# A change to a kernel

A Trainium2 kernel in raw Bass. Each change is traced through the code before it is run; then its result is given, and at the end why.

## The inputs

From the reference program:

~~~python
D_MODEL = 1024
BATCH = 1
SEQ = 128
DEPTH = 1
DEC_BATCH = 1
DEC_SEQ = 1024
PAST_LEN = 128
GRID_W = 64
RWKV_HEADS = 8
RWKV_HEAD_DIM = 64
RWKV_WIDTH = RWKV_HEADS * RWKV_HEAD_DIM
DECAY_LORA = 64
ICLR_LORA = 64
GATE_LORA = 128
N_DIRS = 2
FOURIER_GROUPS = 4
FOURIER_GROUP_DIM = 128
FOURIER_WIDTH = FOURIER_GROUPS * FOURIER_GROUP_DIM
N_BRANCHES = 2
D_FF = 2816
N_MOD = 9
NORM_EPS = 1e-6
GN_EPS = 64e-5
OFF_WD = 3 * RWKV_WIDTH
OFF_AD = OFF_WD + N_DIRS * DECAY_LORA
OFF_GD = OFF_AD + N_DIRS * ICLR_LORA
OFF_F = OFF_GD + GATE_LORA
OFF_GATE = OFF_F + FOURIER_WIDTH
PROJ_W = OFF_GATE + N_BRANCHES * D_MODEL
kernel_name = "hybrid_rwkv7_fnet_macaron_diffusion_step"
_drawn_inputs = setup_inputs
def setup_inputs(seed: int = 0) -> dict:
    key = jax.random.key(seed)
    ks = iter(jax.random.split(key, 40))
    nrm = lambda shape, s: jax.random.normal(next(ks), shape, jnp.float32) * s
    L, D = DEPTH, D_MODEL
    st_shape = (DEC_BATCH, DEPTH, RWKV_HEADS, RWKV_HEAD_DIM, RWKV_HEAD_DIM)
    conv = nrm((L, 3, 3 * RWKV_WIDTH), 0.2)
    conv = conv.at[:, 1].add(1.0)
    return {
        "x_prompt": nrm((BATCH, SEQ, D), 1.0),
        "x_sample": nrm((DEC_BATCH, DEC_SEQ, D), 1.0),
        "state_rwkv_fwd": nrm(st_shape, 0.5),
        "state_rwkv_bwd": nrm(st_shape, 0.5),
        "c": nrm((DEC_BATCH, D), 1.0),
        "c_ctx": nrm((D,), 1.0),
        "ada_w": nrm((L, D, N_MOD * D), 0.5 * D ** -0.5),
        "ada_b": nrm((L, N_MOD * D), 0.01),
        "norm_w": 1.0 + nrm((L, 3, D), 0.02),
        "ffn1_w13": nrm((L, D, 2 * D_FF), D ** -0.5),
        "ffn1_w2": nrm((L, D_FF, D), D_FF ** -0.5),
        "ffn2_w13": nrm((L, D, 2 * D_FF), D ** -0.5),
        "ffn2_w2": nrm((L, D_FF, D), D_FF ** -0.5),
        "w_in": nrm((L, D, PROJ_W), D ** -0.5),
        "gate_b": nrm((L, N_BRANCHES, D), 0.1),
        "conv_rkv": conv,
        "w0": nrm((L, N_DIRS, RWKV_WIDTH), 2.0) - 2.0,
        "w_up": nrm((L, N_DIRS, DECAY_LORA, RWKV_WIDTH), 0.5 * DECAY_LORA ** -0.5),
        "a0": nrm((L, N_DIRS, RWKV_WIDTH), 0.5),
        "a_up": nrm((L, N_DIRS, ICLR_LORA, RWKV_WIDTH), 0.5 * ICLR_LORA ** -0.5),
        "g_up": nrm((L, GATE_LORA, RWKV_WIDTH), GATE_LORA ** -0.5),
        "k_k": 0.85 + nrm((L, RWKV_WIDTH), 0.1),
        "k_a": 1.0 + nrm((L, RWKV_WIDTH), 0.1),
        "r_k": nrm((L, RWKV_HEADS, RWKV_HEAD_DIM), 0.1),
        "lnx_w": 1.0 + nrm((L, RWKV_WIDTH), 0.02),
        "lnx_b": nrm((L, RWKV_WIDTH), 0.02),
        "w_o_rwkv": nrm((L, RWKV_WIDTH, D), RWKV_WIDTH ** -0.5),
        "w_fourier": nrm((L, FOURIER_WIDTH, D), FOURIER_WIDTH ** -0.5),
        "w_out": nrm((L, D, D), D ** -0.5),
        "final_norm": 1.0 + nrm((D,), 0.02),
    }
def setup_inputs(seed=0):
    import zlib
    import numpy as np
    out = dict(_drawn_inputs(seed))
    spreads = {}
    factors = {'state_rwkv_fwd': 8.0,
     'state_rwkv_bwd': 8.0,
     'gate_b': 7.455,
     'lnx_w': 8.0,
     'lnx_b': 8.0,
     'final_norm': 2.932}
    for name, (base, spread) in spreads.items():
        noise = np.random.default_rng([zlib.crc32(name.encode()), seed]).standard_normal(out[name].shape)
        drawn = base * np.exp(spread * noise) if base else spread * noise
        out[name] = __import__('jax').numpy.asarray(drawn.astype(out[name].dtype))
    for name, factor in factors.items():
        out[name] = (out[name] * factor).astype(out[name].dtype)
    return out
~~~

## The kernel

This version passes the check below. Parts that the changes do not touch are left out, as marked.

~~~python
from contextlib import ExitStack, contextmanager
import numpy as np
import concourse.bass as bass
from concourse import mybir
ALU = mybir.AluOpType
ACT = mybir.ActivationFunctionType
F32 = mybir.dt.float32
F32R = mybir.dt.float32r
P = 128
D = 1024
KT = D // P
T_CTX = 128
T_LAT = 1024
T = T_CTX + T_LAT
CH = 384
NC = T // CH
F_TILES = 2816 // P
HEADS, HD = 8, 64
W = HEADS * HD
CT = W // P
# ... lines 21 to 29 left out
J_END = 35
# ... lines 31 to 34 left out
for _name, _n in (("ada_b", 72), ("norm_w", 24), ("final_norm", 8), ("gate_b", 16), ("conv", 36),
                  ("w0", 8), ("a0", 8), ("k_k", 4), ("k_a", 4), ("r_k", 4), ("lnx_w", 4),
# ... lines 37 to 42 left out
class Kit:
    def __init__(self, nc, ctx, dram):
# ... lines 45 to 50 left out
        self.gate = self.resident("gate", [P, 3, KT, 2])
        self.ones = self.resident("ones", [P, P])
        self.eps = self.resident("eps", [P, 2])
# ... lines 54 to 56 left out
    def sem(self, name):
        s = self.nc.alloc_semaphore(name)
        self.stage_sems.append(s)
        return s
# ... lines 61 to 66 left out
    def col(self, name, i=0, n=1):
        a = PACK[name][0]
        return self.vec[:, a + i:a + i + n]
# ... lines 70 to 76 left out
def run(nc, parts):
    with nc.Block() as block:
        @block.sync
        def _(sp):
            for part in parts:
                part.sync(sp)
        @block.scalar
        def _(act):
            for part in parts:
                part.scalar(act)
        @block.vector
        def _(dve):
            for part in parts:
                part.vector(dve)
        @block.gpsimd
        def _(pool):
            for part in parts:
                part.gpsimd(pool)
        @block.tensor
        def _(pe):
            for part in parts:
                part.tensor(pe)
class Roots:
    SQ = 3
    def __init__(self, kit, ctx, tag, prev, banks, n_inv):
        self.kit, self.nc, self.prev, self.banks, self.n_inv = kit, kit.nc, prev, banks, n_inv
        buf = lambda name, shape: ctx.enter_context(kit.nc.sbuf_tensor(f"{name}_{tag}", shape, F32))
        self.sq = buf("square", [P, 2, self.SQ, CH])
# ... lines 105 to 114 left out
    def square(self, eng, owner, c, i):
# ... lines 116 to 136 left out
    def root(self, act, c):
        act.wait_ge(self.stat_done, KT * (c + 1))
        self.nc.scalar.activation(self.inv[:, c % self.n_inv], self.kit.banks[self.banks[c]][:, 0:CH], ACT.Sqrt,
                                  scale=1.0 / D, bias=self.kit.eps[:, 0:1]).then_inc(self.rms_ready, 1)
# ... lines 141 to 145 left out
class Following(Roots):
# ... lines 147 to 150 left out
        buf = lambda name, shape: ctx.enter_context(kit.nc.sbuf_tensor(f"{name}_n{n}", shape, F32))
# ... lines 152 to 160 left out
    def affine(self, c, k, cond):
# ... lines 162 to 216 left out
    def high(self, act, m):
        c, k = divmod(m, KT)
        act.wait_ge(self.xn_ready, m + 1)
        for cond, a, b in segments(c):
            scale, shift = self.affine(c, k, cond)
# ... lines 222 to 224 left out
        if m % 2 == 0:
            self.full_free(act, m)
            for cond, a, b in segments(c):
                scale, shift = self.affine(c, k, cond)
# ... lines 229 to 231 left out
    def scalar(self, act, first_high):
        for i in range(4):
            self.square(act, 0, 0, i)
        act.wait_ge(self.prev.g_ready, self.prev.pairs * 6)
        first_high()
        self.root(act, 0)
        for i in range(3):
            self.square(act, 0, 1, i)
        for m in range(3):
            self.high(act, m)
        self.square(act, 0, 1, 3)
        for m in range(3, 6):
            self.high(act, m)
        self.root(act, 1)
        self.square(act, 0, 2, 0)
        self.square(act, 0, 2, 1)
        self.high(act, 6)
        self.square(act, 0, 2, 2)
        self.high(act, 7)
        self.square(act, 0, 2, 3)
        for m in range(KT, NC * KT):
            if m == KT + 3:
                act.wait_ge(self.xn_ready, KT)
                self.root(act, 2)
            self.high(act, m)
    def odd_full(self, pool, m):
# ... lines 258 to 260 left out
        for cond, a, b in segments(c):
            ins = self.nc.gpsimd.tensor_scalar(self.full[m % DEEP][:, a:b], self.xn[m % DEEP][:, a:b],
                                               *self.affine(c, k, cond), ALU.mult, ALU.add)
        ins.then_inc(self.full_ready[1], 1)
    def pool(self, pool):
        for i in range(4):
            self.square(pool, 1, 0, i)
        for i in range(3):
            self.square(pool, 1, 1, i)
        for m in range(NC * KT):
# ... lines 271 to 274 left out
            if m == 1:
                self.square(pool, 1, 1, 3)
            if m in (3, 5, 6, 7):
                self.square(pool, 1, 2, (3, 5, 6, 7).index(m))
    def tensor(self, pe):
        self.stats(pe, 2)
class Opening:
# ... lines 282 to 288 left out
    def __init__(self, kit, ctx, scratch, tag):
        nc = kit.nc
        self.nc = nc
        with ExitStack() as before:
            self.first = before.enter_context(nc.sbuf_tensor("ada_first", [P, 2, 4, 2, D], F32))
# ... lines 294 to 298 left out
        self.kit, self.n, self.h_hi, self.h_lo = kit, 0, h_hi, h_lo
        buf = lambda name, shape: scratch.enter_context(nc.sbuf_tensor(f"{name}_n0", shape, F32))
        self.sq = buf("square", [P, 3, 2, CH])
# ... lines 302 to 316 left out
        self.S = {q: kit.sem(q) for q in names}
# ... lines 318 to 335 left out
        kit = self.kit
# ... lines 337 to 412 left out
    def scalar(self, act, split_weights):
        nc, kit, S = self.nc, self.kit, self.S
# ... lines 415 to 421 left out
        def root(c):
            act.wait_ge(self.stat_done, KT * (c + 1))
            nc.scalar.activation(self.inv[:, c], kit.banks[4 + c][:, 0:CH], ACT.Sqrt, scale=1.0 / D,
                                 bias=kit.eps[:, 0:1]).then_inc(self.rms_ready, 1)
# ... lines 426 to 428 left out
        for c in range(NC):
            root(c)
# ... lines 431 to 443 left out
    def pool(self, pool):
        nc, kit, S = self.nc, self.kit, self.S
        nc.gpsimd.memset(self.cs[:], 0.0).then_inc(S["cond_cleared"], 1)
        nc.gpsimd.memset(kit.ones[:], 1.0).then_inc(S["ones_ready"], 1)
        nc.gpsimd.memset(kit.eps[:, 0:1], NORM_EPS).then_inc(S["ones_ready"], 1)
        nc.gpsimd.memset(kit.eps[:, 1:2], GN_EPS).then_inc(S["ones_ready"], 1)
# ... lines 450 to 479 left out
        S = self.S
# ... lines 481 to 502 left out
        nc, kit = self.nc, self.kit
# ... lines 504 to 508 left out
    def gates(self, n, ready):
        kit = self.kit
        self.nc.vector.tensor_scalar(kit.gate[:, n], kit.mod[:, 3 * n + 2], 1.0 if n == 1 else 0.5, None, ALU.mult)\
# ... lines 512 to 525 left out
        nc, kit, S = self.nc, self.kit, self.S
# ... lines 527 to 556 left out
def hidden_stage(kit, tag, tiles, ku, w_up, w_down, norm, moving, combine, gate, prev=None, after=None):
# ... lines 558 to 571 left out
    part = Part()
    part.tiles, part.pairs, part.up_done, part.x_added, part.g_ready, part.w_ready = \
        tiles, pairs, up_done, x_added, g_ready, w_ready
    with ExitStack() as ctx:
        buf = lambda name, shape, dt=F32: ctx.enter_context(nc.sbuf_tensor(f"{name}_{tag}", shape, dt))
# ... lines 577 to 638 left out
        def scalar(act):
            def high(q, f, slot, pair, first):
# ... lines 641 to 647 left out
            def step(i, par, c, early, last):
# ... lines 649 to 658 left out
                for q, ahead in SPLITS[par, c]:
                    if not (last and par + ahead == 2):
                        high(q, i * 2 + (par + ahead), (par + ahead) % 2, i, early and par + ahead < 2)
            def first_weights():
                for q in "ab":
                    high(q, 0, 0, 0, True)
# ... lines 665 to 687 left out
        def vector(dve):
            def add_to_x(i, c, d):
                dve.wait_ge(down_done, i * 24 + (c * 8 + d + 1))
                for cond, a, b in segments(c):
                    xs = kit.x[:, d, c * CH + a:c * CH + b]
                    ins = nc.vector.scalar_tensor_tensor(xs, kit.banks[4 + d % 4][:, a:b],
                                                         kit.gate[:, gate, d, cond:cond + 1], xs,
# ... lines 695 to 745 left out
            part.follow.beside_vector(dve, lambda c, d: add_to_x(pairs - 1, c, d))
# ... lines 747 to 764 left out
        def tensor(pe):
# ... lines 766 to 791 left out
            def down(i, c, first=False, stats=None):
# ... lines 793 to 795 left out
                for d in range(KT):
# ... lines 797 to 804 left out
                    if d == 3 and stats is not None:
                        part.follow.stats(pe, stats)
# ... lines 807 to 830 left out
    part.engines(sync, scalar, vector, gpsimd, tensor)
    if prev:
        prev.follow = norm_part
    return part
# ... lines 835 to 846 left out
def ffn(kit, tag, n, w13, w2, prev=None):
# ... lines 848 to 855 left out
class Constants:
    def __init__(self, kit, ctx):
        self.squares = ctx.enter_context(kit.nc.sbuf_tensor("squares", [P, 2, P], F32))
        self.ident, self.pair_ones = self.squares[:, 0], self.squares[:, 1]
# ... lines 860 to 864 left out
def projection(kit, mix, x_saved, cst, kd_sum, streams, v_back, g_last, prev):
# ... lines 866 to 876 left out
    S = {q: kit.sem("wo_" + q) for q in names}
# ... lines 878 to 883 left out
    part = lambda c: slice(c * CH, (c + 1) * CH)
# ... lines 885 to 891 left out
    with ExitStack() as ctx:
        buf = lambda name, shape, dt=F32: ctx.enter_context(nc.sbuf_tensor(name, shape, dt))
# ... lines 894 to 910 left out
        def sync(sp):
# ... lines 912 to 915 left out
            for dst, src in ((cst.squares, "squares"), (lora_w, "lora_up")):
# ... lines 917 to 919 left out
            def load_keys(kc):
# ... lines 921 to 923 left out
                sp.dma_start(kk[:, kc % 2], mix[CT + kc]).then_inc(kk_in[kc % 2], 16)
# ... lines 925 to 931 left out
            for p in range(J_END):
# ... lines 933 to 936 left out
                if conv_index(p) is not None:
                    sp.wait_ge(conv_done, conv_index(p) + 1)
                    sp.dma_start(mix[j][:, 0:T_CTX], row[:, par, 1:T_CTX + 1]).then_inc(row_stored[par], 16)
                    sp.dma_start(mix[j][:, T_CTX:T], row[:, par, T_CTX + 3:T + 3]).then_inc(row_stored[par], 16)
                else:
# ... lines 942 to 948 left out
                    sp.dma_start(mix[j], row[:, par, 0:T]).then_inc(row_stored[par], 16)
# ... lines 950 to 953 left out
                if p == 3:
                    rows_stored(2)
                    for m in range(2):
                        for d in range(2):
                            sp.dma_start(lora[LORA * m:LORA * (m + 1), d], mix[J_WD + m][LORA * d:LORA * (d + 1)])\
# ... lines 959 to 965 left out
                if w == 0:
# ... lines 967 to 972 left out
                    sp.dma_start(k_row, mix[CT + ct]).then_inc(S["k_in"], 16)
                    if ct + 1 < CT:
                        load_keys(ct + 1)
                if w == 3:
# ... lines 977 to 982 left out
                    sp.dma_start(r_row, mix[ct]).then_inc(S["r_in"], 16)
# ... lines 984 to 991 left out
        def scalar(act):
            def high(p, first=False):
# ... lines 994 to 997 left out
            def first_weights():
                high(0, True)
                high(1, True)
            norm.scalar(act, first_weights)
            def learning(ct, d, c):
# ... lines 1003 to 1006 left out
                for m, (dst, name, ready) in enumerate(((rates[:, d], "w0", "lam_ready"), (learn[:, d], "a0", "a_ready"))):
                    act.wait_ge(S["lora_done"], 2 * n + m + 1)
                    src, bias = bank[6 + m], kit.col(name, d * CT + ct)
                    if d == 0:
                        ins = nc.scalar.activation(dst[:, part(c)], src[:, 0:CH], ACT.Sigmoid, bias=bias)
# ... lines 1012 to 1019 left out
            def kept(ct, d):
                act.wait_ge(S["a_ready"], 6 * ct + (3 if d else 6))
                nc.scalar.activation(keep[:, d], learn[:, d], ACT.Identity, scale=kit.col("k_a", ct),
                                     bias=cst.one_minus_ka[:, ct:ct + 1]).then_inc(S["tka_ready"], 1)
# ... lines 1024 to 1032 left out
            def square(kc):
# ... lines 1034 to 1037 left out
            def root(kc, c):
                act.wait_ge(S["kk_summed"], kc * NC + c + 1)
                nc.scalar.activation(sq[:, part(c)], bank[6 + c % 2][:, 0:CH], ACT.Sqrt).then_inc(S["kk_rooted"], 1)
            for p in range(J_END):
# ... lines 1042 to 1047 left out
                for c in range(NC):
# ... lines 1049 to 1057 left out
                    elif j in (J_WD, J_AD, J_GD):
                        func = {J_WD: ACT.Tanh, J_AD: ACT.Copy, J_GD: ACT.Sigmoid}[j]
                        ins = nc.scalar.activation(row[:, par, part(c)], src[:, 0:CH], func)
# ... lines 1061 to 1068 left out
                    else:
                        ins = nc.scalar.activation(row[:, par, part(c)], src[:, 0:CH], ACT.Sigmoid,
                                                   bias=kit.col("gate_b", j - J_GATE))
                    ins.then_inc(evicted, 1)
                    if c == 0 and 2 <= p + 1 < J_END:
                        high(p + 1)
                    if (p, c) == (W_AT - 2, 0):
                        square(0)
                    if (p, c) == (W_AT - 1, 0):
                        root(0, 0)
                        root(0, 1)
                    if (p, c) == (W_AT - 1, 2):
                        root(0, 2)
                    if w is None:
                        continue
                    if w == 1:
                        if c == 0:
                            kept(ct, 1)
                        if c == 1 and ct + 1 < CT:
                            square(ct + 1)
                    if w == 2:
                        if c == 0:
                            kept(ct, 0)
                        if c == 2 and ct + 1 < CT:
                            root(ct + 1, 0)
                            root(ct + 1, 1)
                    if w == 3 and c == 1:
                        if ct + 1 < CT:
                            root(ct + 1, 2)
# ... lines 1098 to 1108 left out
        def vector(dve):
# ... lines 1110 to 1113 left out
            nc.vector.tensor_scalar(cst.one_minus_ka[:], kit.col("k_a", 0, CT), -1.0, 1.0,
# ... lines 1115 to 1117 left out
            def convolve(p):
# ... lines 1119 to 1125 left out
                nc.vector.tensor_scalar(out, padded[:, par, 0:T + 2], kit.col("conv", j), None, ALU.mult)\
                    .then_inc(tap_done, 1)
                for t in (1, 2):
                    dve.wait_ge(tap_done, q * 2 + t)
                    ins = nc.vector.scalar_tensor_tensor(out, padded[:, par, t:T + 2 + t], kit.col("conv", 12 * t + j),
                                                         out, ALU.mult, ALU.add)
                    ins.then_inc(tap_done if t == 1 else conv_done, 1)
            def scale(kc):
                dve.wait_ge(kk_in[kc % 2], 16 * (kc // 2 + 1))
                nc.vector.tensor_scalar(kk[:, kc % 2], kk[:, kc % 2], kit.col("k_k", kc), None, ALU.mult)\
                    .then_inc(S["kk_scaled"], 1)
            def divide(kc, chunks=range(NC)):
                for c in chunks:
                    m, v = kc * NC + c + 1, sq[:, part(c)]
# ... lines 1140 to 1144 left out
                    nc.vector.tensor_tensor(kk[:, kc % 2, part(c)], kk[:, kc % 2, part(c)], v, ALU.mult)\
# ... lines 1146 to 1254 left out
        def tensor(pe):
            norm.tensor(pe)
            def lora_up(ct, d, c):
# ... lines 1258 to 1263 left out
                for m, ready in enumerate(("lam_ready", "a_ready")):
                    pe.wait_ge(S[ready], n)
                    rows = slice(LORA * m, LORA * (m + 1))
                    nc.tensor.matmul(bank[6 + m][:, 0:CH], lora_w[rows, d, ct * P:(ct + 1) * P], lora[rows, d, part(c)],
                                     start=True, stop=True).then_inc(S["lora_done"], 1)
            def sums(kc, c):
# ... lines 1270 to 1274 left out
                nc.tensor.matmul(bank[6 + c % 2][:, 0:CH], cst.pair_ones, sq[:, part(c)], start=True, stop=True)\
                    .then_inc(S["kk_summed"], 1)
            def product(p, c):
# ... lines 1278 to 1284 left out
                for k in range(KT):
                    cols, toks = slice(k * P, (k + 1) * P), part(c)
# ... lines 1287 to 1295 left out
            for p in range(2, J_END):
                for c in range(NC):
# ... lines 1298 to 1302 left out
                    if w == 2 and c < 2 and ct + 1 < CT:
                        sums(ct + 1, c)
                    if w == 3 and c == 1 and ct + 1 < CT:
                        sums(ct + 1, 2)
                    if p == W_AT - 1:
                        if c == 0:
                            pe.wait_ge(const_loaded, 32)
                            sums(0, 0)
                            sums(0, 1)
                        if c == 2:
                            sums(0, 2)
# ... lines 1314 to 1322 left out
def scans(kit, cst, streams, v_rows, n_blocks, x_blocks, o, g_last, states_in, states_out, prev):
# ... lines 1324 to 1330 left out
    S = {q: kit.sem("sc_" + q) for q in names}
# ... lines 1332 to 1340 left out
    with ExitStack() as ctx:
        buf = lambda name, shape, dt=F32: ctx.enter_context(nc.sbuf_tensor("sc_" + name, shape, dt))
# ... lines 1343 to 1654 left out
        def tensor(pe):
# ... lines 1656 to 1682 left out
            def turn_values(n):
# ... lines 1684 to 1690 left out
                for ct in range(CT):
                    ins = nc.tensor.transpose(bank[7][:, ct * P:(ct + 1) * P], vs[:, n % BKV, ct], cst.ident)
                ins.then_inc(S["full7"], 1)
            def turn_keys(n, c):
                fill7(n, f"kb{c}")
                for ct in range(CT):
                    ins = nc.tensor.transpose(bank[7][:, ct * P:(ct + 1) * P],
                                              bk[:, n % BKV, ct, 2 * c:2 * c + 2].rearrange("p q t -> p (q t)"), cst.ident)
                ins.then_inc(S["full7"], 1)
            def turn_a(n):
# ... lines 1701 to 1703 left out
                for ct in range(CT):
                    ins = nc.tensor.transpose(bank[4][:, ct * P:(ct + 1) * P], ar[:, n % AR, 0, ct], cst.ident)
# ... lines 1706 to 1757 left out
                return ins
            for m in slots:
                n, k = m + 1, m + 4
                if live(k):
                    within(k, 0)
                if live(m):
                    correct(m, 0)
                if n == 0:
                    pe.wait_ge(S["preset"], 7)
                if live(n):
                    pe.wait_ge(x_in[n % 2], 128 * (n // 2 + 1))
                    pe.wait_ge(S["n45_ready"], 2 * n + 1)
                    if n:
                        fill6(n, "q4")
                    fill7(n, "y")
                    for ct, e, h in heads:
                        q_done = next_to(n, 0, xy16[:, n % 2, 1], h, False)
                        y_done = before_chunk(n, h, ct, e)
                    q_done.then_inc(S["full6"], 1)
                    y_done.then_inc(S["full7"], 1)
                if live(m):
                    for ct, e, h in heads:
                        read_out(m, 0, ct, e)
                    write(m, 0)
                    outputs(m, 0)
                if live(k):
                    within(k, 1)
                if live(n):
                    inverses_of_32(n)
                if live(m):
                    correct(m, 1)
                if live(n):
                    turn_a(n)
                    fill6(n, "q5")
                    pe.wait_ge(S["n45_ready"], 2 * n + 2)
                    fill7(n, "kb0")
                for ct, e, h in heads:
                    if live(n):
                        q_done = next_to(n, 1, y_wide, h, True)
                    if live(m):
                        read_out(m, 1, ct, e)
                if live(n):
                    q_done.then_inc(S["full6"], 1)
                if live(m):
                    write(m, 1)
                    outputs(m, 1)
                if live(n):
                    turn_keys(n, 0)
                    fill6(n, "x64")
                    for h in range(HEADS):
                        for c in range(2):
                            ins = product(bank[6], q_plus, x_wide, h, 1 - c, c)
                    ins.then_inc(S["full6"], 1)
                    turn_keys(n, 1)
                    pe.wait_ge(S["a_out"], n + 1)
                    pe.wait_ge(S["free6"], f6(n, "x64"))
                    for ct, e, h in heads:
                        for c in range(2):
                            ins = mm(bank[4 + c][half(e), ct * CK:(ct + 1) * CK], a_tall[half(c), ct, e],
                                     x_wide[half(c), h], start=True, stop=True)
                            if h == HEADS - 1:
                                ins.then_inc(S["wa_done"], 1)
                if live(m + 2):
                    turn_values(m + 2)
                if live(n):
                    if n:
                        pe.wait_ge(S["u_act"], 2 * n)
                        pe.wait_ge(S["u_dve"], 2 * n)
                    for ct, e, h in heads:
                        for c in range(2):
                            ins = mm(bank[e][half(c), ct * HD:(ct + 1) * HD], x_wide[half(c), h], y[half(c), h],
                                     start=(ct == 0), stop=False, skip_group_check=True)
                    ins.then_inc(S["wy_done"], 1)
    part = Part()
    part.engines(sync, scalar, vector, gpsimd, tensor)
    return part
def head_norm(kit, cst, mix, o, kd_sum, o_hi, o_lo, waves):
    nc = kit.nc
    s = {q: kit.sem("hn_" + q) for q in (
        "loaded", "mean_done", "centered", "rk_ones", "rk_ready", "squared", "var_done", "rooted", "inverted", "scaled",
# ... lines 1838 to 1849 stand in the diff
        bank = lambda m, q: kit.banks[4 * (m % 2) + q][:, 0:CH]
        waves_bank = lambda u: kit.banks[4 * (u % 2) + 3]
        def skewed(stages):
            for t in range(steps + max(lag for lag, _ in stages)):
                for lag, piece in stages:
                    if 0 <= t - lag < steps:
# ... lines 1856 to 1867 stand in the diff
            sp.dma_start(waves.dft[:], kit.dram["dft_latents"]).then_inc(s["dft_in"], 16)
        def tensor(pe):
            def sums(m):
                if m >= 2:
                    pe.wait_ge(s["rooted"], m - 1)
                nc.tensor.matmul(bank(m, 0), cst.pair_ones, at(o, m), start=True, stop=True).then_inc(s["mean_done"], 1)
            def variance(m):
# ... lines 1875 to 1881 stand in the diff
                nc.tensor.matmul(bank(m, 1), rk_ones[:, ct_of(m)], at(kd_sum, m), start=True, stop=True)\
                    .then_inc(s["bonus_done"], 1)
            def gate(m):
                if m >= 2:
                    pe.wait_ge(s["gated"], m - 1)
                elif m == 0:
                    pe.wait_ge(s["loaded"], 32)
                nc.tensor.matmul(bank(m, 2), g_up[:, ct_of(m) * P:(ct_of(m) + 1) * P], gd[:, part(m)],
                                 start=True, stop=True).then_inc(s["gate_done"], 1)
            def channels(u):
                if u >= 11:
                    return
                pe.wait_ge(s["f_in"], 32)
                if u >= 2:
                    pe.wait_ge(s["g_ready"], u - 1)
                out = waves_bank(u)
                if u < 2:
                    for q in range(2):
                        ins = nc.tensor.matmul(out[:, q * 2 * FD:(q + 1) * 2 * FD], f[:, 2 * u + q, 0:T_CTX], cs[:],
                                               start=True, stop=True)
                for q in range(FG):
                    if u == 2:
                        ins = nc.tensor.matmul(out[0:2, q * FD:(q + 1) * FD], f[:, q, T_CTX:T_CTX + 512:256], cs[:, 0:FD],
                                               start=True, stop=True)
                    if u > 2:
                        i, odd = (u - 3) % 4, (u - 3) // 4
                        ins = nc.tensor.matmul(out[:, q * FD:(q + 1) * FD],
# ... lines 1909 to 1915 stand in the diff
                act.wait_ge(s["rk_ready"], m + 1)
                nc.scalar.activation(at(r, m), at(o, m), ACT.Square).then_inc(s["squared"], 1)
            def root(m):
                act.wait_ge(s["var_done"], m + 1)
                nc.scalar.activation(at(r, m), bank(m, 0), ACT.Sqrt, scale=1.0 / HD, bias=kit.eps[:, 1:2])\
                    .then_inc(s["rooted"], 1)
            def affine(m):
                act.wait_ge(s["scaled"], m + 1)
                nc.scalar.activation(at(r, m), at(o, m), ACT.Identity, scale=kit.col("lnx_w", ct_of(m)),
                                     bias=kit.col("lnx_b", ct_of(m))).then_inc(s["affine"], 1)
            def high(m):
                act.wait_ge(s["gated"], m + 1)
                nc.scalar.activation(at(o_hi, m), at(o, m), ACT.Copy).then_inc(s["hi_ready"], 1)
            def channels(u):
                if u >= 11:
                    return
                act.wait_ge(s["g_done"], u + 1)
                src = waves_bank(u)
                if u < 2:
                    for q in range(2):
                        ins = nc.scalar.activation(waves.g_ctx[:, :, 2 * u + q], src[:, q * 2 * FD:(q + 1) * 2 * FD]
                                                   .rearrange("p (a t) -> p a t", a=2), ACT.Copy)
                elif u == 2:
                    ins = nc.scalar.activation(waves.g_left[0:2, :], src[0:2, :], ACT.Copy)
# ... lines 1940 to 1946 stand in the diff
                nc.vector.scalar_tensor_tensor(at(o, m), bank(m, 0), -1.0 / HD, at(o, m), ALU.mult, ALU.add)\
                    .then_inc(s["centered"], 1)
            def normed(m):
                dve.wait_ge(s["rooted"], m + 1)
                nc.vector.reciprocal(at(kd_sum, m), at(r, m)).then_inc(s["inverted"], 1)
                dve.wait_ge(s["inverted"], m + 1)
                nc.vector.tensor_tensor(at(o, m), at(o, m), at(kd_sum, m), ALU.mult).then_inc(s["scaled"], 1)
            def bonus(m):
                dve.wait_ge(s["bonus_done"], m + 1)
                dve.wait_ge(v_loaded[ct_of(m)], 16)
                nc.vector.tensor_tensor(at(v, m), bank(m, 1), at(v, m), ALU.mult).then_inc(s["bonus_v"], 1)
            def gated(m):
                dve.wait_ge(s["with_bonus"], m + 1)
                dve.wait_ge(s["gate_done"], m + 1)
# ... lines 1961 to 1972 stand in the diff
                nc.gpsimd.tensor_tensor(at(v, m), at(v, m), at(r, m), ALU.add).then_inc(s["with_bonus"], 1)
            def low(m):
                pool.wait_ge(s["hi_ready"], m + 1)
                nc.gpsimd.tensor_tensor(at(o_lo, m), at(o, m), at(o_hi, m).bitcast(F32), ALU.subtract)\
                    .then_inc(s["lo_ready"], 1)
            skewed([(0, weighted), (2, with_bonus), (3, low)])
    part_of = Part()
    part_of.engines(sync, scalar, vector, gpsimd, tensor)
    part_of.s, part_of.steps = s, steps
    return part_of
class Waves:
    def __init__(self, kit, before):
        nc = kit.nc
        buf = lambda name, shape: before.enter_context(nc.sbuf_tensor(name, shape, F32))
        self.g = buf("fo_g", [P, 8, FG * FD])
        self.g_ctx, self.g_left = buf("fo_g_ctx", [P, 2, FG, FD]), buf("fo_g_left", [P, FG * FD])
    def matrices(self, kit, ctx):
        with ExitStack() as before:
            self.dft = before.enter_context(kit.nc.sbuf_tensor("fo_dft", [P, DFT_W], F32))
        self.dft_lo = ctx.enter_context(kit.nc.sbuf_tensor("fo_dft_lo", [P, DFT_LEFT], F32R))
        ctx.enter_context(kit.nc.sbuf_tensor("fo_dft_rest", [P, DFT_W - DFT_LEFT], F32))
        self.dft_ctx = ctx.enter_context(kit.nc.sbuf_tensor("fo_dft_ctx", [P, 2, T_CTX], F32))
def fourier(kit, waves, f_hi, f_lo, x_saved, prev):
    nc = kit.nc
    s = {q: kit.sem("fo_" + q) for q in (
        "ctx_done", "ctx_ready", "hi", "lo", "left_hi", "left_lo", "done", "odd_ready", "whole", "out_hi", "out_lo",
        "ctx_hi", "ctx_lo", "x_in")}
    with ExitStack() as ctx:
        buf = lambda name, shape, dt=F32: ctx.enter_context(nc.sbuf_tensor(name, shape, dt))
        dft, dft_lo, g, g_left = waves.dft, waves.dft_lo, waves.g, waves.g_left
        dft_hi, left_rows = buf("fo_dft_hi", [P, DFT_LEFT], F32R), buf("fo_left_rows", [P, 512], F32R)
        g_hi, g_lo = buf("fo_g_hi", [P, 8, FG * FD], F32R), buf("fo_g_lo", [P, 8, FG * FD], F32R)
        left_hi, left_lo = buf("fo_left_hi", [P, FG * FD], F32R), buf("fo_left_lo", [P, FG * FD], F32R)
        ctx_out = buf("fo_ctx_out", [P, FG * T_CTX])
        odd, whole = buf("fo_odd", [P, 2, 512]), buf("fo_whole", [P, 2, T_LAT])
        bank = kit.banks
        ORDER = [4, 5, 6, 7, 0, 1, 2, 3]
        cols = lambda i: slice(512 * i, 512 * i + 512)
        by_group = lambda v: v.rearrange("p (g t) -> p g t", g=FG)
        def sync(sp):
            sp.wait_ge(prev.s["lo_ready"], prev.steps)
            for k in range(KT):
                sp.dma_start(kit.x[:, k], x_saved[k]).then_inc(s["x_in"], 16)
        def tensor(pe):
            pe.wait_ge(prev.s["dft_in"], 32)
            pe.wait_ge(prev.s["g_ready"], 11)
            for q in range(FG):
                for p in range(2):
                    ins = nc.tensor.matmul(bank[3][:, q * P:(q + 1) * P], waves.g_ctx[:, p, q], waves.dft_ctx[:, p],
                                           start=(p == 0), stop=(p == 1))
            ins.then_inc(s["ctx_done"], 1)
            for q in (0, 3, 1, 2):
                extra, ch = bank[4 + q][:, 0:512:256], slice(q * FD, (q + 1) * FD)
                if q < 3:
                    pe.wait_ge(prev.s[("rooted", "bonus_v", "gated")[q]], prev.steps)
                for i in range(4):
                    at = DFT_EXTRA + 2 * i
                    nc.tensor.matmul(extra, g[:, i, ch], dft[:, at:at + 2], start=(i == 0), stop=False, skip_group_check=True)
                nc.tensor.matmul(extra, waves.g_left[0:2, ch], dft[0:2, DFT_LEFT:DFT_EXTRA:256], start=False, stop=False,
                                 skip_group_check=True)
            for q in range(FG):
                ch = slice(q * FD, (q + 1) * FD)
                if q == 3:
                    pe.wait_ge(s["ctx_ready"], 1)
                for n, i in enumerate(ORDER):
                    if q == 0:
                        pe.wait_ge(s["lo"], 2 * n + 2)
                    out = bank[q if i < 4 else 4 + q]
                    for m, (w, v) in enumerate(((g_lo, dft_hi), (g_hi, dft_lo), (g_hi, dft_hi))):
                        nc.tensor.matmul(out[:], w[:, i, ch], v[:, cols(i)], start=(n == 4 and m == 0), stop=(n == 3 and m == 2),
                                         skip_group_check=True)
                if q == 0:
                    pe.wait_ge(s["left_lo"], 1)
                for w in (left_lo, left_hi):
                    ins = nc.tensor.matmul(bank[q][:], w[0:2, ch], left_rows[0:2, :], start=False, stop=(w is left_hi),
                                           skip_group_check=True)
                ins.then_inc(s["done"], 1)
        def scalar(act):
            copy = lambda out, src: nc.scalar.activation(out, src, ACT.Copy)
            act.wait_ge(prev.s["dft_in"], 32)
# ... lines 2053 to 2111 left out
    part = Part()
    part.engines(sync, scalar, vector, gpsimd, tensor)
    part.s, part.before = s, prev.s
    return part
class Merge:
    on_pool = True
    def __init__(self, kit, mix):
        self.kit, self.nc, self.mix = kit, kit.nc, mix
# ... lines 2120 to 2124 left out
    def load(self, sp, f, slot, first, g32_ready):
        if not first:
            self.kit.hold(sp, g32_ready, f * 3 - 3)
        for b in range(2):
            sp.dma_start(self.gates[:, slot, b], self.mix[f + (J_GATE + KT * b)]).then_inc(self.loaded[slot], 16)
# ... lines 2130 to 2148 left out
def merge(kit, mix, halves, after):
    return hidden_stage(kit, "merge", KT, CT, (kit.dram["w_rwkv"], kit.dram["w_fourier"]), kit.dram["w_out"],
                 None, halves, Merge(kit, mix), 1, after=after)
def final_norm(kit, out, prev):
    nc = kit.nc
    scaled, stored = kit.sem("fn_scaled"), kit.sem("fn_stored")
    with ExitStack() as ctx:
# ... lines 2156 to 2158 left out
        def scale(dve, m):
            c, k = divmod(m, KT)
            nc.vector.scalar_tensor_tensor(at(y, k, c), at(kit.x, k, c), kit.col("final_norm", k), norm.inv[:, c],
# ... lines 2162 to 2179 left out
        def scalar(act):
            for c in range(NC):
                for i in range(4):
                    norm.square(act, 0, c, i)
                norm.root(act, c)
# ... lines 2185 to 2189 left out
        def gpsimd(pool):
            for c in range(NC):
                for i in range(4):
                    norm.square(pool, 1, c, i)
# ... lines 2194 to 2199 left out
def program(nc, dram, y_out, states_out):
    scratch = lambda name, shape, dt=F32: nc.dram_tensor(name, shape, dt).ap()
    mix, x_saved = scratch("mix", (J_END, P, T)), scratch("x_saved", (KT, P, T))
# ... lines 2203 to 2205 left out
    with ExitStack() as ctx:
        kit = Kit(nc, ctx, dram)
        mixer = ExitStack()
        with ExitStack() as decays:
            with kit.stage():
                first = ffn(kit, "ffn1", 0, "ffn1_w13", "ffn1_w2")
                cst = Constants(kit, mixer)
                o, kd_sum = kit.x[:, 0:CT], kit.x[:, CT:KT]
                g_last = decays.enter_context(nc.sbuf_tensor("g_last", [P, 2, CT, T // CK], F32))
                second = projection(kit, mix, x_saved, cst, kd_sum, streams, v_back, g_last, first)
                third = scans(kit, cst, streams, (mix[2 * CT:3 * CT], v_back), n_blocks, x_blocks, o, g_last,
# ... lines 2217 to 2224 left out
        with kit.stage():
            with ExitStack() as ctx_fourier:
                waves.matrices(kit, ctx_fourier)
                of_heads = head_norm(kit, cst, mix, o, kd_sum, *halves[0], waves)
                mixed = fourier(kit, waves, *halves[1], x_saved, of_heads)
            merged = merge(kit, mix, halves, mixed)
# ... lines 2231 to 2269 left out
def kernel(x_prompt, x_sample, state_rwkv_fwd, state_rwkv_bwd, c, c_ctx, ada_w, ada_b, norm_w, ffn1_w13, ffn1_w2,
           ffn2_w13, ffn2_w2, w_in, gate_b, conv_rkv, w0, w_up, a0, a_up, g_up, k_k, k_a, r_k, lnx_w, lnx_b,
# ... lines 2272 to 2275 left out
    vectors = dict(ada_b=ada_b, norm_w=norm_w, final_norm=final_norm, gate_b=gate_b, conv=conv_rkv, w0=w0, a0=a0,
                   k_k=k_k, k_a=k_a, r_k=r_k, lnx_w=lnx_w, lnx_b=lnx_b)
    rows = [a(vectors[n]).reshape(-1, P) for n in PACK if n != "c"] + [a(c_ctx).reshape(-1, P), a(c).reshape(-1, P)]
    features, context, latents = dft_arrays()
    pair_ones = np.kron(np.eye(2, dtype=np.float32), np.ones((HD, HD), np.float32))
# ... lines 2281 to 2285 left out
    arrays = {
# ... lines 2287 to 2297 left out
        "masks": mask_array(), "reset": reset_array(), "squares": np.stack([np.eye(P, dtype=np.float32), pair_ones], 1),
# ... lines 2299 to 2311 left out
~~~

## The check

Each version is built for the chip and then run in the instruction-level simulator with its race detector on. The run must end, and the outputs must be finite and agree with the reference within bounds. A version can fail by a data race, a semaphore race, a deadlock, NaN or inf, wrong values, a read of memory that it has not written, or a refusal by the build. The simulator fills memory that was never written with NaN and refuses most reads of bytes that still belong to an earlier tile.

## Change 1, to the kernel above

~~~diff
--- before.py
+++ after.py
@@ -1838,12 +1838,14 @@
         "affine", "bonus_done", "bonus_v", "with_bonus", "gate_done", "gated", "hi_ready", "lo_ready",
         "f_in", "dft_in", "g_done", "g_ready")}
     r_loaded, v_loaded = ([kit.sem(f"hn_{q}_loaded{ct}") for ct in range(CT)] for q in "rv")
+    r_first = [kit.sem(f"hn_r_first{c}") for c in range(NC)]
     with ExitStack() as ctx:
         buf = lambda name, shape, dt=F32: ctx.enter_context(nc.sbuf_tensor(name, shape, dt))
         r, v = buf("hn_r", [P, CT, T]), buf("hn_v", [P, CT, T])
         gd, g_up = buf("hn_gd", [P, T]), buf("hn_g_up", [P, W])
         rk_ones = buf("hn_rk_ones", [P, CT, P])
         f, cs = buf("fo_f", [P, FG, T]), buf("fo_cs", [P, 2 * FD])
+        one_root = buf("hn_one_root", [P, 1])
         steps = CT * NC
         ct_of, part = (lambda m: m // NC), (lambda m: slice(m % NC * CH, m % NC * CH + CH))
         at = lambda a, m: a[:, ct_of(m), part(m)]
@@ -1856,12 +1858,16 @@
                         piece(t - lag)
         def sync(sp):
             for ct in range(CT):
-                sp.dma_start(r[:, ct], mix[ct]).then_inc(r_loaded[ct], 16)
+                if ct == 0:
+                    for c in range(NC):
+                        sp.dma_start(r[:, 0, part(c)], mix[0][:, part(c)]).then_inc(r_first[c], 16)
+                else:
+                    sp.dma_start(r[:, ct], mix[ct]).then_inc(r_loaded[ct], 16)
+                sp.dma_start(v[:, ct], mix[2 * CT + ct]).then_inc(v_loaded[ct], 16)
                 if ct == 0:
                     sp.dma_start(g_up[:], kit.dram["g_up"]).then_inc(s["loaded"], 16)
                     sp.dma_start(gd[:], mix[J_GD]).then_inc(s["loaded"], 16)
-                sp.dma_start(v[:, ct], mix[2 * CT + ct]).then_inc(v_loaded[ct], 16)
-                if ct == 0:
+                if ct == 1:
                     sp.dma_start(cs[:], kit.dram["dft_features"]).then_inc(s["f_in"], 16)
                     sp.dma_start(f[:], mix[J_F:J_GATE].rearrange("c p t -> p c t")).then_inc(s["f_in"], 16)
             sp.dma_start(waves.dft_ctx[:], kit.dram["dft_context"]).then_inc(s["dft_in"], 16)
@@ -1875,7 +1881,7 @@
                 pe.wait_ge(s["squared"], m + 1)
                 nc.tensor.matmul(bank(m, 0), cst.pair_ones, at(r, m), start=True, stop=True).then_inc(s["var_done"], 1)
             def bonus(m):
-                pe.wait_ge(s["rk_ones"], CT)
+                pe.wait_ge(s["rk_ones"], ct_of(m) + 1)
                 pe.wait_ge(s["rk_ready"], m + 1)
                 if m >= 2:
                     pe.wait_ge(s["bonus_v"], m - 1)
@@ -1909,7 +1915,7 @@
                                                f[:, q, T_CTX + 512 * (1 - odd):][:, i * P:(i + 1) * P],
                                                cs[:, odd * FD:(odd + 1) * FD], start=True, stop=True)
                 ins.then_inc(s["g_done"], 1)
-            skewed([(0, sums), (1, bonus), (1, variance), (2, gate), (2, channels)])
+            skewed([(0, sums), (1, bonus), (1, variance), (2, gate), (4, channels)])
         def scalar(act):
             def square(m):
                 act.wait_ge(s["centered"], m + 1)
@@ -1940,7 +1946,8 @@
                 else:
                     ins = nc.scalar.activation(waves.g[:, u - 3], src[:], ACT.Copy)
                 ins.then_inc(s["g_ready"], 1)
-            skewed([(0, square), (1, root), (2, channels), (2, affine), (3, high)])
+            nc.scalar.activation(one_root[:], kit.eps[:, 0:1], ACT.Sqrt)
+            skewed([(0, square), (1, root), (2, affine), (3, high), (4, channels)])
         def vector(dve):
             def center(m):
                 dve.wait_ge(s["mean_done"], m + 1)
@@ -1961,12 +1968,12 @@
                 nc.vector.tensor_tensor(at(o, m), bank(m, 2), at(v, m), ALU.mult).then_inc(s["gated"], 1)
             skewed([(0, center), (2, bonus), (3, gated), (1, normed)])
         def gpsimd(pool):
-            for ct in range(CT):
-                nc.gpsimd.tensor_scalar(rk_ones[:, ct], cst.pair_ones, kit.col("r_k", ct), None, ALU.mult)\
-                    .then_inc(s["rk_ones"], 1)
             def weighted(m):
-                pool.wait_ge(r_loaded[ct_of(m)], 16)
+                pool.wait_ge(r_loaded[ct_of(m)] if ct_of(m) else r_first[m], 16)
                 nc.gpsimd.tensor_tensor(at(kd_sum, m), at(r, m), at(kd_sum, m), ALU.mult).then_inc(s["rk_ready"], 1)
+                if m % NC == 0:
+                    nc.gpsimd.tensor_scalar(rk_ones[:, ct_of(m)], cst.pair_ones, kit.col("r_k", ct_of(m)), None, ALU.mult)\
+                        .then_inc(s["rk_ones"], 1)
             def with_bonus(m):
                 pool.wait_ge(s["affine"], m + 1)
                 pool.wait_ge(s["bonus_v"], m + 1)
~~~

### Trace

1. Hunks in order.
 - `r_first`: three new semaphores. `one_root`: a new [P, 1] SBUF buffer after `cs`.
 - sync: `r[:, 0]` arrives as three column chunks, each with its own semaphore. `v[:, ct]` moves ahead of `g_up`/`gd`. `cs` and `f` move from trip 0 to trip 1.
 - PE `bonus`: the `rk_ones` wait goes from 4 to `ct_of(m) + 1`.
 - PE `skewed`: `channels` lag 2 becomes 4.
 - ACT: a Sqrt of `kit.eps` into `one_root`. `channels` goes from lag 2, before `affine`, to lag 4, after `high`.
 - Pool: the `rk_ones` loop is dissolved into `weighted`. The r wait takes `r_first[m]` for ct 0.

2. DMA side. NC = 3, CT = 4, steps = 12. Chunks c = 0, 1, 2 cover columns 0:384, 384:768 and 768:1152, which are all of `r[:, 0]`. `weighted(m)` waits `r_first[m]` for m = 0, 1, 2, so the index stays below 3, then `r_loaded[1..3]` for m = 3..11. Each of those semaphores has one DMA and a wait for the full 16. `r_loaded[0]` has no increment now; does anyone still wait on it? Its only printed reader was the replaced line, and only `part_of.s` and `steps` leave the function. The Trainium skill's DMA page warns about partial counts on a shared semaphore. `loaded` and `f_in` each carry two DMAs and are awaited at 32, the total, so both must have landed.

3. Other touches of `r[:, 0]`. ACT `square(m)` overwrites `at(r, m)` after `rk_ready` m+1, which follows `weighted(m)`, which waited for its own chunk. The chunks are disjoint, so a later one landing does not touch an earlier one.

4. `rk_ones`. Pool issues it at m = 0, 3, 6, 9, just after the product, giving values 1 to 4. PE `bonus(0..2)` needs 1, `bonus(3)` needs 2, `bonus(11)` needs 4. Only Pool increments it. `bonus(3)` reads `rk_ones[:, 1]`, the second slice written. Both inputs, `cst.pair_ones` and the `r_k` column, come from earlier stages and are in SBUF. `rk_ready` is attached to the `kd_sum` product, and `bonus` waits for both.

5. Could the later Pool work close a cycle? At trip t Pool runs `weighted(t)`, `with_bonus(t-2)`, `low(t-3)`. PE `bonus(3)` at t = 4 needs `weighted(3)`. Ahead of it Pool has `with_bonus(0)`, needing affine 1 (ACT t = 2) and bonus_v 1 (DVE t = 2, from PE `bonus(0)` at t = 1), and at t = 3 nothing before `weighted(3)`. These are all earlier trips.

6. PE and ACT orders in full. Trip t on PE: `sums(t)` needs rooted t-1 (ACT trip t-1); `bonus(t-1)` needs bonus_v t-2 (DVE trip t-1); `variance(t-1)` needs squared t (ACT trip t-1); `gate(t-2)` needs gated t-3 (DVE trip t-1); `channels(t-4)` needs g_ready t-5 (ACT trip t-2). ACT trip t: `square(t)` needs centered t+1, following PE `sums(t)`; `root(t-1)` needs PE trip t; `affine(t-2)` needs scaled t-1 (DVE trip t-1); `high(t-3)` needs gated t-2 (DVE trip t); `channels(t-4)` needs g_done t-3 (PE trip t). DVE trip t puts `gated(t-3)` before `normed(t-1)`; gated needs with_bonus t-2, Pool trip t-1, and that needs affine t-2, ACT trip t-1. No edge points forward. First trips: t = 4 runs `channels(0)`. Last: t = 14 runs `channels(10)`, and t = 15 calls u = 11, which returns on both engines, so counts end at 11.

7. PSUM. `waves_bank(u)` is bank 3 or 7, apart from banks 0-2 and 4-6. PE `channels(u)` for u = 2 waits g_ready 1, so ACT has left bank 3. For u = 10 it waits 9, covering u = 8 in the same bank. After that, `fourier` PE waits `prev.s["g_ready"], 11` before writing bank 3, and bank 7 was last read by u = 9. Banks 4, 5, 6 keep waits on rooted, bonus_v and gated at 12. No two engines meet in a bank.

8. `f`, `cs` arrival. Every PE `channels` waits f_in 32 first. SP has no visible wait before these loads, so later placement only delays.

9. A lost implication: formerly `channels(10)` on ACT came at t = 12, before `high(11)` at t = 14. Now `high(11)` precedes `channels(10)` at t = 14, so lo_ready 12 no longer implies g_ready 11. Who rests on lo_ready? `fourier` sync waits `lo_ready` at 12 and then loads `kit.x`, the home of `o` and `kd_sum`. `channels` touches neither. The last users of `o` and `kd_sum` lie behind `low(11)`: `high(11)` waits gated, which follows normed and bonus. That load stays ordered.

10. Fourier buffers over head_norm's. Taking DFT_LEFT as 4096 from the eight 512 columns, r spans 0..18432, v to 36864, gd to 41472, g_up to 43520, rk_ones to 45568, f to 64000, cs to 65024. `dft_hi` and `left_rows` lie on r; g_hi on v; g_lo from 34816 to 51200, reaching f; `whole` runs from 61440 to 69632. Fourier work on ACT follows `channels(10)`, which waited g_done 11, so PE has finished f and cs; `high(11)` covers r and v. PE waits g_ready explicitly. Lines 2053 to 2111, with the other engines' waits, are left out and cannot be judged.

11. `one_root`. It sits near byte 65024, inside the later `whole`, so growth stays below fourier's own peak. Its write has no increment. Is it ordered with the writer of `whole`? The Trainium skill's PSUM page calls ScalarE's queue strict FIFO, and its semaphore rule makes attached increments fire on completion; the existing two-part `channels(0)` likewise increments only on its second copy. The printed matmuls into the result banks wait on `lo` and `ctx_ready`, far behind g_ready 11, which ACT raised long after. The input `kit.eps[:, 0:1]` was memset in the opening stage and holds 1e-6, a valid Sqrt input; nobody reads the output. The form matches the bias-free Sqrt in `projection`.

12. Semaphore budget: 22 + 8 + 3 in head_norm and 14 in fourier; the change adds only the 3.

13. Weighing: arithmetic is unchanged, all counts are reached and no cycle forms. The riskiest change is ACT's `channels(10)` moving behind `high(11)`; for the printed readers it is closed by `pe.wait_ge(prev.s["g_ready"], 11)` and ACT's own order. The remaining doubt is a left-out DVE, Pool or merge line leaning on gated or lo_ready for `waves.g` or `f`. The forecast is that the version passes.

Verdict before the run: it passes the check (chance of passing: 87 in 100).

### Result

The version passed the check. It also gave the right result on a Trainium2 chip.

## Why change 1 passed

A near version failed with a data race:

~~~text
RaceCondition: Single-core race (core 0)
WRITE(x) without proper synchronization with prior op READ(x) which is PE instruction #11584, but this WRITE is only synchronized with PE instructions through #11583.
Prior Instruction I-18070 :  PE Matmult wait:S[hn_rk_ready]>=1 out=[dt.float32@bank1_set:[[512, 128], [1, 384]]] in=[dt.float32@x_set+4608:[[9216, 128], [1, 384]], dt.float32@hn_rk_ones_set:[[512, 128], [1, 128]]] start_tensor_calc=True stop_tensor_calc=True tile_size=(128, 128) tile_position=(0, 0)  update:S[hn_bonus_done]++1
[cut]
~~~

From that version to this one:

~~~diff
--- before.py
+++ after.py
@@ -1916,5 +1916,5 @@
                                                cs[:, odd * FD:(odd + 1) * FD], start=True, stop=True)
                 ins.then_inc(s["g_done"], 1)
-            skewed([(0, sums), (1, variance), (1, bonus), (2, gate), (4, channels)])
+            skewed([(0, sums), (1, bonus), (1, variance), (2, gate), (4, channels)])
         def scalar(act):
             def square(m):
~~~

The tightest point is PE's order inside one trip. `normed(m)` on DVE overwrites `at(kd_sum, m)` with the reciprocal, and PE's `bonus(m)` reads that slice. Before that overwrite `normed` waits only for `rooted`, which comes from `root`, which waits for `var_done` from PE's `variance(m)`. DVE's own wait on `bonus_done` comes a trip later: `normed(0)` runs at t = 1, DVE `bonus(0)` at t = 2.

The line that keeps it right is `skewed([(0, sums), (1, bonus), (1, variance), ...])`. The Trainium skill's PSUM page says matmuls start and complete in program order, so `var_done` m+1 also covers `bonus(m)`. The rewritten list keeps that pair's order and moves only `channels`.

The near version swaps the pair. Its message names the read: a matmul waiting `hn_rk_ready` >= 1, reading `x_set+4608` (4 × 1152, the start of `kd_sum`) and `hn_rk_ones_set`, updating `hn_bonus_done`. That is `bonus(0)`. The write is synchronized only through #11583, likely `variance(0)`, one before #11584. The message does not print the writer; likely it is the reciprocal. The deciding rule, that a wait on an earlier PE instruction does not cover a later one, comes from the message.

The trace in hindsight. The forecast was right, but no step closed the tightest hazard. Step 6 lists `bonus(t-1)` ahead of `variance(t-1)` and tests only for cycles. Step 9 covers `kd_sum` only against the later `kit.x` load. That `normed` overwrites what PE `bonus` reads is never asked. Steps 6 and 7 hold for the moved `channels`, and step 4 holds for `rk_ones` (1 to 4). Step 10 rests on a guessed DFT_LEFT and on left-out lines, and step 9's wider question on left-out readers. The pass does not give the value of DFT_LEFT, but it shows that the simulator found no fault in this version from the overlaid buffers or from the left-out lines, including any waits on `gated` or `lo_ready`; the chip run gave the right result.

To carry over. When a per-engine list of pipelined pieces is rewritten, check for each buffer overwritten in place whether the overwriter's wait comes from the last reader on that engine or from a compute instruction placed after it; here `var_done` covers `bonus` only because `bonus` is issued before `variance`.
